# Reworked start-up order with DMA transposes for later row blocks, a deferred queue for the pooling vector ops, and a relocated warm-up tile

A Trainium2 kernel in raw Bass for eight cores, reviewed for correctness before it was run.

## The reference

~~~python
import math
import jax, jax.numpy as jnp
from jax import lax
import numpy as np
D_MODEL = 1024
BATCH = 4
SEQ = 4096
DEPTH = 1
N_META = 16
CONV_WIDTH = D_MODEL
CONV_KERNEL = 31
POOL_WIDTH = D_MODEL
POOL_WINDOWS = (2, 4, 8, 16)
N_POOL_GROUPS = len(POOL_WINDOWS)
POOL_GROUP_DIM = POOL_WIDTH // N_POOL_GROUPS
N_BRANCHES = 2
D_FF = int(math.ceil(8 * D_MODEL / 3 / 256) * 256)
D_IN = 2 * CONV_WIDTH + POOL_WIDTH + N_BRANCHES * D_MODEL
RMS_EPS = 1e-6
LN_EPS = 1e-5
kernel_name = "hybrid_conv_pool_gated_encoder_block"
def rms_norm(x, g):
    xf = x.astype(jnp.float32)
    y = xf * lax.rsqrt(jnp.mean(xf * xf, axis=-1, keepdims=True) + RMS_EPS)
    return (y * g.astype(jnp.float32)).astype(x.dtype)
def layer_norm(x, g, b):
    xf = x.astype(jnp.float32)
    mu = jnp.mean(xf, axis=-1, keepdims=True)
    xc = xf - mu
    var = jnp.mean(xc * xc, axis=-1, keepdims=True)
    y = xc * lax.rsqrt(var + LN_EPS)
    return (y * g.astype(jnp.float32) + b.astype(jnp.float32)).astype(x.dtype)
def conformer_conv(a_val, a_gate, w_dw, b_dw, ln_g, ln_b, w_conv_out):
    a = a_val * jax.nn.sigmoid(a_gate)
    pad = CONV_KERNEL // 2
    a = lax.conv_general_dilated(
        a, w_dw[:, None, :].astype(a.dtype),
        window_strides=(1,), padding=[(pad, pad)],
        dimension_numbers=("NWC", "WIO", "NWC"),
        feature_group_count=a.shape[-1]) + b_dw
    a = jax.nn.silu(layer_norm(a, ln_g, ln_b))
    return a @ w_conv_out
def multi_scale_pool(p, w_pool, pool_scale, w_pool_out):
    B, T, C = p.shape
    pf = p.astype(jnp.float32)
    cs = jnp.concatenate([jnp.zeros((B, 1, C), jnp.float32), jnp.cumsum(pf, axis=1)], axis=1)
    t = jnp.arange(T)
    outs = []
    for k, w in enumerate(POOL_WINDOWS):
        left = w // 2
        right = w - 1 - left
        lo = jnp.clip(t - left, 0, T)
        hi = jnp.clip(t + right + 1, 0, T)
        sl = slice(k * POOL_GROUP_DIM, (k + 1) * POOL_GROUP_DIM)
        csg = cs[..., sl]
        s = jnp.take(csg, hi, axis=1) - jnp.take(csg, lo, axis=1)
        cnt = (hi - lo).astype(jnp.float32)[None, :, None]
        outs.append(s / cnt - pf[..., sl])
    m = jnp.stack(outs, axis=2).astype(p.dtype)
    m = jnp.einsum("btgc,gcd->btgd", m, w_pool).reshape(B, T, C)
    return (m * pool_scale) @ w_pool_out
def setup_inputs(seed: int = 0) -> dict:
    key = jax.random.key(seed)
    ks = jax.random.split(key, 24)
    f32 = jnp.float32
    L, D = DEPTH, D_MODEL
    def nrm(k, shape, fan_in):
        return jax.random.normal(k, shape, f32) * (fan_in ** -0.5)
    def gain(k, shape):
        return 1.0 + 0.05 * jax.random.normal(k, shape, f32)
    return {
        "x": jax.random.normal(ks[0], (BATCH, SEQ, D), f32),
        "meta_tokens": jax.random.normal(ks[1], (N_META, D), f32),
        "g_mix": gain(ks[2], (L, D)),
        "w_in": nrm(ks[3], (L, D, D_IN), D),
        "b_gate": 0.02 * jax.random.normal(ks[4], (L, N_BRANCHES * D), f32),
        "w_dw": nrm(ks[5], (L, CONV_KERNEL, CONV_WIDTH), CONV_KERNEL),
        "b_dw": 0.02 * jax.random.normal(ks[6], (L, CONV_WIDTH), f32),
        "ln_g": gain(ks[7], (L, CONV_WIDTH)),
        "ln_b": 0.02 * jax.random.normal(ks[8], (L, CONV_WIDTH), f32),
        "w_conv_out": nrm(ks[9], (L, CONV_WIDTH, D), CONV_WIDTH),
        "w_pool": nrm(ks[10], (L, N_POOL_GROUPS, POOL_GROUP_DIM, POOL_GROUP_DIM), POOL_GROUP_DIM),
        "pool_scale": gain(ks[11], (L, POOL_WIDTH)),
        "w_pool_out": nrm(ks[12], (L, POOL_WIDTH, D), POOL_WIDTH),
        "w_o": nrm(ks[13], (L, D, D), D),
        "g_ffn": gain(ks[14], (L, D)),
        "w_ffn_gate": nrm(ks[15], (L, D, D_FF), D),
        "w_ffn_up": nrm(ks[16], (L, D, D_FF), D),
        "w_ffn_down": nrm(ks[17], (L, D_FF, D), D_FF),
        "g_final": gain(ks[18], (D,)),
    }
def reference(x, meta_tokens, g_mix, w_in, b_gate, w_dw, b_dw, ln_g, ln_b, w_conv_out,
              w_pool, pool_scale, w_pool_out, w_o, g_ffn, w_ffn_gate, w_ffn_up,
              w_ffn_down, g_final):
    B = x.shape[0]
    meta = jnp.broadcast_to(meta_tokens[None].astype(x.dtype), (B, N_META, D_MODEL))
    h = jnp.concatenate([meta, x], axis=1)
    c1 = CONV_WIDTH
    c2 = 2 * CONV_WIDTH
    c3 = c2 + POOL_WIDTH
    c4 = c3 + D_MODEL
    for l in range(DEPTH):
        u = rms_norm(h, g_mix[l])
        z = u @ w_in[l]
        gates = jax.nn.sigmoid(z[..., c3:] + b_gate[l])
        y_conv = conformer_conv(z[..., :c1], z[..., c1:c2], w_dw[l], b_dw[l],
                                ln_g[l], ln_b[l], w_conv_out[l])
        y_pool = multi_scale_pool(z[..., c2:c3], w_pool[l], pool_scale[l], w_pool_out[l])
        merged = gates[..., :D_MODEL] * y_conv + gates[..., D_MODEL:] * y_pool
        h = h + merged @ w_o[l]
        v = rms_norm(h, g_ffn[l])
        f = jax.nn.silu(v @ w_ffn_gate[l]) * (v @ w_ffn_up[l])
        h = h + f @ w_ffn_down[l]
    h = rms_norm(h, g_final)
    return h[:, N_META:, :]
~~~

## The kernel before

This version passed the check below.

~~~python
import numpy as np
import ml_dtypes
import concourse.bass as bass
import concourse.mybir as mybir
from concourse.bass_utils import run_bass_kernel_spmd
F32 = mybir.dt.float32
BF16 = mybir.dt.bfloat16
ALU = mybir.AluOpType
AF = mybir.ActivationFunctionType
D = 1024
KC = 8
SEQ = 4096
BATCH = 4
NMETA = 16
DFF = 2816
NFC = DFF // 128
NCORES = 8
TOK = 2048
TT = 1024
NT = TOK // TT
NB = TT // 512
HALO = 15
EXT = TT + 2 * HALO + 2
REPW = EXT - 3
EXTP = 1056
XROWS = TOK + EXT - TT
WINS = (2, 4, 8, 16)
RMS_EPS = 1e-6
LN_EPS = 1e-5
GRAN = 64
PSUM_G0 = 10_000_000
RING = 21
UNIT = 1024
PC_BGA, PC_BGB, PC_BDW, PC_LNG, PC_LNB, PC_PSC = 0, 8, 16, 24, 32, 40
PC_COLS = 48
P1_STEPS = ["v0", "v1", "p6", "v2", "p7", "c0", "v3", "c1", "w3", "p4", "v4", "c2", "p5", "v5", "c3", "w2",
            "p2", "v6", "c4", "v7", "c5", "p3", "w1", "p0", "c6", "w0", "p1", "c7"]
P2_STEPS = ["G0", "G1", "P0", "P1", "G2", "P2", "G3", "Y0.0", "Y1.0", "Y2.0", "Y0.1", "Y1.1", "Y2.1", "P3", "Y3.0", "Y3.1"]
for _c in range(4, KC):
    P2_STEPS += [f"G{_c}", f"P{_c}", f"Y{_c}.0", f"Y{_c}.1"]
START = """L3 B0 T0 I4 L4 A1 E0d B1 T1 I4 L5 A2 E1d B2 T2 L6 A3 B3 E2d T3 A4 W1 G00 E3d L7 A5 W1 B4 T4 H00 A6 E4a B5 T5
V00 C0 A7 W1 E5d G01 B6 T6 H01 A8 W1 E6a B7 T7 V01 G10 E7d B8 T8 W2 H10 E8d G02 H02 V10 G11 H11 V02 R0 V11
G12 H12 V12 S0""".split()
def unit_order():
    names = []
    for st in P1_STEPS:
        c = st[1:]
        if st[0] == "v":
            names += [f"val{c}", f"gate{c}"]
        elif st[0] == "p":
            names.append(f"pool{c}")
        elif st[0] == "c":
            names.append(f"cl{c}")
        elif st[0] == "w":
            names += [f"pr{2 * int(c)}", f"pr{2 * int(c) + 1}"]
    for st in P2_STEPS:
        c = st[1:].split(".")[0]
        if st[0] == "G":
            names += [f"gA{c}", f"gB{c}"]
        elif st[0] == "Y" and f"co{c}" not in names:
            names.append(f"co{c}")
    names += [f"wo{k}" for k in range(KC)]
    for f in range(NFC):
        names += [f"fg{f}", f"fu{f}"]
    names += [f"fd{h}_{t}" for h in range(2) for t in range(NFC // 2)]
    return names
UNITS = unit_order()
NU = len(UNITS)
class Prod:
    def __init__(self, sem, inc):
        self.sem = sem
        self.inc = inc
        self.count = 0
class Rec(Prod):
    def __init__(self, name, sem, is_pe=False):
        super().__init__(sem, 1)
        self.name = name
        self.is_pe = is_pe
        self.ops = []
        self.waited = {}
class Sched:
    def __init__(self, nc):
        self.nc = nc
        self.bases = {}
        self.lw = {}
        self.rd = {}
        self.gcache = {}
    def gran(self, ap):
        name = ap.tensor.name
        if name not in self.bases:
            return ()
        key = (name, ap.offset, tuple(ap.ap), str(ap.dtype))
        g = self.gcache.get(key)
        if g is not None:
            return g
        base = self.bases[name]
        esz = mybir.dt.size(ap.dtype)
        dims = [(int(s), int(c)) for (s, c) in list(ap.ap)[1:]]
        if not dims:
            dims = [(1, 1)]
        ls, lc = dims[-1]
        outer = dims[:-1]
        span = ((lc - 1) * abs(ls) + 1) * esz if ls != 0 else esz
        pitch, parts = int(ap.ap[0][0]), int(ap.ap[0][1])
        p0, free = (int(ap.offset) // pitch, int(ap.offset) % pitch) if pitch > 0 else (0, int(ap.offset))
        groups = range(p0 // 32, (p0 + parts - 1) // 32 + 1)
        offs = [free * esz]
        for (s, c) in outer:
            if s == 0 or c == 1:
                continue
            offs = [o + i * s * esz for o in offs for i in range(c)]
        gs = set()
        for o in offs:
            lo = (base + o)
            hi = lo + span
            gs.update(4 * t + q for t in range(lo // GRAN, (hi - 1) // GRAN + 1) for q in groups)
        g = frozenset(gs)
        self.gcache[key] = g
        return g
    def _deps(self, rg, wg, prod, val):
        deps = {}
        def upd(p, v):
            if deps.get(p, 0) < v:
                deps[p] = v
        lw, rd = self.lw, self.rd
        for g in rg:
            w = lw.get(g)
            if w is not None:
                upd(*w)
        for g in wg:
            w = lw.get(g)
            if w is not None:
                upd(*w)
            r = rd.get(g)
            if r:
                for p, v in r.items():
                    upd(p, v)
        for g in rg:
            r = rd.get(g)
            if r is None:
                rd[g] = {prod: val}
            else:
                r[prod] = val
        for g in wg:
            lw[g] = (prod, val)
            rd[g] = None
        return deps
    def _waits(self, rec, deps):
        for p, v in deps.items():
            if p is rec:
                if rec.is_pe:
                    continue
                assert v <= rec.count, "self-dependency on unsignaled op"
            if rec.waited.get(p, 0) >= v:
                continue
            rec.waited[p] = v
            rec.ops.append(("wait", p.sem, v))
    def _sets(self, reads, writes, xr, xw):
        rg = set(xr)
        for a in reads:
            rg.update(self.gran(a))
        wg = set(xw)
        for a in writes:
            wg.update(self.gran(a))
        return rg, wg
    def op(self, rec, fn, reads, writes, signal=True, xr=(), xw=()):
        rg, wg = self._sets(reads, writes, xr, xw)
        deps = self._deps(rg, wg, rec, rec.count + 1)
        self._waits(rec, deps)
        rec.ops.append(("ins", fn, signal))
        if signal:
            rec.count += 1
    def dma(self, rec, dsem, out_ap, in_ap, xr=(), xw=(), val=None):
        rg, wg = self._sets([in_ap], [out_ap], xr, xw)
        if val is None:
            val = dsem.count + 16
        deps = self._deps(rg, wg, dsem, val)
        self._waits(rec, deps)
        rec.ops.append(("dma", out_ap, in_ap, dsem.sem))
        dsem.count += 16
    def wait_prod(self, rec, prod):
        if prod.count > 0 and rec.waited.get(prod, 0) < prod.count:
            rec.waited[prod] = prod.count
            rec.ops.append(("wait", prod.sem, prod.count))
def replay(e, rec):
    for o in rec.ops:
        if o[0] == "wait":
            e.wait_ge(o[1], o[2])
        elif o[0] == "ins":
            r = o[1](e)
            if o[2]:
                r.then_inc(rec.sem, 1)
        else:
            e.dma_start(out=o[1], in_=o[2]).then_inc(o[3], 16)
def build_nc():
    nc = bass.Bass("TRN2", target_bir_lowering=False)
    S = Sched(nc)
    xe = nc.dram_tensor("xe", [XROWS, D], F32, kind="ExternalInput")
    wst = nc.dram_tensor("wst", [NU, 128, UNIT], F32, kind="ExternalInput")
    wp_d = nc.dram_tensor("wpt", [4, 128, 512], F32, kind="ExternalInput")
    pc_d = nc.dram_tensor("pc", [128, PC_COLS], F32, kind="ExternalInput")
    gb_d = nc.dram_tensor("gb", [128, 3 * D], F32, kind="ExternalInput")
    id_d = nc.dram_tensor("ident", [128, 128], BF16, kind="ExternalInput")
    ic_d = nc.dram_tensor("invc", [128, 32], F32, kind="ExternalInput")
    out_d = nc.dram_tensor("out", [TOK, D], F32, kind="ExternalOutput")
    base0 = (nc.sbuf_base + 63) // 64 * 64
    top = nc.sbuf_top
    def alloc_at(name, shape, dt, off):
        t = nc.alloc_sbuf_tensor_at(name, list(shape), dt, offset=off)
        S.bases[t.name] = off
        return t
    class Area:
        def __init__(self, start, end):
            self.cur = start
            self.end = end
        def get(self, name, shape, dt):
            size = int(np.prod(shape[1:])) * mybir.dt.size(dt)
            off = self.cur
            self.cur += (size + 63) // 64 * 64
            assert self.cur <= self.end, (name, self.cur, self.end)
            return alloc_at(name, shape, dt, off)
    fix = Area(base0, top)
    ring = [fix.get(f"wr{i}", [128, UNIT], BF16) for i in range(RING)]
    wpf = fix.get("wpf", [128, KC, D], BF16)
    uT = fix.get("uT", [128, KC, EXTP], BF16)
    gb = fix.get("gb_s", [128, 3, D], F32)
    pc = fix.get("pc_s", [128, PC_COLS], F32)
    ident = fix.get("ident_s", [128, 128], BF16)
    ones = fix.get("ones_s", [128, 128], F32)
    nhalf = fix.get("nhalf_s", [128, 16], F32)
    hsum = fix.get("hsum", [128, 16], F32)
    cA = fix.get("cA", [128, KC, 32], BF16)
    cP = fix.get("cP", [128, KC, 32], F32)
    lnst = fix.get("lnst", [128, 32], F32)
    invc = fix.get("invc_s", [128, 32], F32)
    NST = 6
    stats = fix.get("stats", [128, NST, 16], F32)
    tmp8 = fix.get("tmp8", [128, 16], F32)
    R0 = fix.cur
    NUB = 4
    ff = Area(R0, top)
    h1 = [ff.get(f"h1_{s}", [128, D], F32) for s in range(8)]
    vT = ff.get("vT", [128, KC, TT], BF16)
    f_start = ff.cur
    fT = ff.get("fT", [128, NFC, TT], BF16)
    f_end = ff.cur
    sgf = [ff.get(f"sgf{i}", [128, 512], F32) for i in range(2)]
    s_end = ff.cur
    xt = [ff.get(f"xt{i}", [128, D], F32) for i in range(3)]
    ub_start = ff.cur
    ub = [ff.get(f"ub{i}", [128, D], BF16) for i in range(NUB)]
    sqj = ff.get("sqj", [128, D], BF16)
    m0 = Area(R0, f_start)
    d_sb = m0.get("d_sb", [128, KC, NB, 512], F32)
    m2T = m0.get("m2T", [128, KC, TT], BF16)
    actT = alloc_at("actT", [128, KC, NB, 1024], BF16, R0)
    m1 = Area(f_start, f_end)
    aT = [m1.get(f"aT{i}", [128, EXTP], BF16) for i in range(3)]
    m1d = Area(ub_start, ub_start + NUB * 2048 + 2048)
    rep = [(m1 if i < 2 else m1d).get(f"rep{i}", [128, 4, EXTP], BF16) for i in range(3)]
    wpt = [m1.get(f"wpt{i}", [128, 512], F32) for i in range(2)]
    wps = [m1.get(f"wps{i}", [128, 512], BF16) for i in range(4)]
    s1 = m1.get("s1", [128, EXTP], F32)
    s2 = m1.get("s2", [128, EXTP], F32)
    psb = m1.get("psb", [128, EXTP], F32)
    m1b = Area(f_end, s_end)
    sg = [m1b.get(f"sg{i}", [128, 512], F32) for i in range(2)]
    m1c = Area(s_end, s_end + 12288)
    acc_s = m1c.get("acc_s", [128, NB, 512], F32)
    acc_q = m1c.get("acc_q", [128, NB, 512], F32)
    sq = [m1c.get(f"sq{i}", [128, 512], F32) for i in range(2)]
    m2 = Area(f_start, s_end)
    mergedT = m2.get("mergedT", [128, KC, TT], BF16)
    m2b = Area(ub_start, ub_start + NUB * 2048)
    sgA = [(m2 if i < 6 else m2b).get(f"sgA{i}", [128, 512], F32) for i in range(8)]
    sgB = [(m2 if i < 6 else m2b).get(f"sgB{i}", [128, 512], F32) for i in range(8)]
    tn = [m2.get(f"tn{i}", [128, 512], F32) for i in range(4)]
    psum = []
    for i in range(8):
        t = nc.alloc_psum_tensor(f"ps{i}", [128, 512], F32)
        S.bases[t.name] = PSUM_G0 * GRAN + i * 2048
        psum.append(t)
    psum_bf = [p.bitcast(BF16) for p in psum]
    bank = [0]
    def nb():
        b = bank[0]
        bank[0] = (b + 1) % 8
        return b
    def sem(name):
        return nc.alloc_semaphore(name)
    PE = Rec("pe", sem("s_pe"), is_pe=True)
    ACT = Rec("act", sem("s_act"))
    DVE = Rec("dve", sem("s_dve"))
    POOL = Rec("pool", sem("s_pool"))
    SP = Rec("sp", sem("s_sp"))
    gb_sem = [Prod(sem(f"d_gb{i}"), 16) for i in range(3)]
    tr_sem = [Prod(sem(f"d_tr{i}"), 16) for i in range(17)]
    wpt_sem = [Prod(sem(f"d_wpt{i}"), 16) for i in range(2)]
    cst = [Prod(sem(f"d_cst{i}"), 16) for i in range(3)]
    ring_sem = [Prod(sem(f"d_wr{i}"), 16) for i in range(RING)]
    xt_sem = [Prod(sem(f"d_xt{i}"), 16) for i in range(3)]
    xh_sem = [Prod(sem(f"d_xh{i}"), 16) for i in range(8)]
    out_sem = [Prod(sem(f"d_out{i}"), 16) for i in range(9)]
    rep_sem = [Prod(sem(f"d_rep{i}"), 16) for i in range(3)]
    def pcc(col, c):
        return pc[:, col + c:col + c + 1]
    seq = [n for i in range(NT) for n in range(NU) if i == 0 or not UNITS[n].startswith("pr")]
    wstate = {"next": 0, "li": 0, "freed": 0, "lead": 8}
    def load_next():
        li = wstate["next"]
        n = seq[li]
        S.dma(POOL, ring_sem[li % RING], ring[li % RING][:], wst.ap()[n])
        wstate["next"] = li + 1
    def prefetch(limit=None):
        end = min(len(seq), wstate["freed"] + RING)
        if limit is not None:
            end = min(end, wstate["next"] + limit)
        while wstate["next"] < end:
            load_next()
    def take(name):
        li = wstate["li"]
        assert UNITS[seq[li]] == name, (UNITS[seq[li]], name)
        assert li < wstate["next"], name
        wstate["li"] = li + 1
        return ring[li % RING]
    def rel(k=1):
        wstate["freed"] += k
        if wstate["lead"] < RING:
            S._waits(POOL, {PE: PE.count})
        room = wstate["li"] + wstate["lead"] - wstate["next"]
        if room > 0:
            prefetch(min(room, k + 1))
    stat_i = [0]
    def stat_slot():
        i = stat_i[0]
        stat_i[0] = (i + 1) % NST
        return stats[:, i, :]
    def mm(out, lhsT, rhs, start, stop, signal):
        S.op(PE, lambda e: e.matmul(out, lhsT=lhsT, rhs=rhs, start=start, stop=stop),
             [lhsT, rhs], [out], signal=signal)
    def mm8(bk, w, rhs_of, n, cc=0):
        for k in range(KC):
            mm(psum[bk][:, 0:n], w[:, k * 128:(k + 1) * 128], rhs_of(k), k == 0, k == KC - 1, k == KC - 1)
    def rms_rstd(src, n):
        st = stat_slot()
        ms, rs, me = st[0:n, 0:1], st[0:n, 1:2], st[0:n, 2:3]
        S.op(ACT, lambda e: e.activation(out=sqj[0:n, :], in_=src, func=AF.Square, scale=1.0 / 32.0, accum_out=ms),
             [src], [sqj[0:n, :], ms])
        S.op(DVE, lambda e: e.tensor_scalar(out=me, in0=ms, scalar1=RMS_EPS, scalar2=None, op0=ALU.add), [ms], [me])
        S.op(POOL, lambda e: e.tensor_tensor(out=rs, in0=me, in1=nhalf[0:n, 0:1], op=ALU.pow), [me, nhalf[0:n, 0:1]], [rs])
        return rs
    def norm_chain(src, n, gidx, q):
        norm_scale(src, n, gidx, q, rms_rstd(src, n))
    def norm_scale(src, n, gidx, q, rs):
        u = ub[q][0:n, :]
        g_ap = gb[0:n, gidx, :]
        S.op(DVE, lambda e: e.scalar_tensor_tensor(out=u, in0=src, scalar=rs, in1=g_ap, op0=ALU.mult, op1=ALU.mult),
             [src, rs, g_ap], [u])
    def transpose_mm(n, q):
        b = nb()
        pb = psum_bf[b]
        idn = ident[0:n, 0:n]
        for k in range(KC):
            o = pb[:, k * 128:k * 128 + n]
            i_ = ub[q][0:n, k * 128:(k + 1) * 128]
            S.op(PE, lambda e, o=o, i_=i_: e.transpose(out=o, in_=i_, identity=idn), [i_, idn], [o],
                 signal=(k == KC - 1))
        return b
    def transpose_evict(n, dstT, col0, b, eng=None):
        pb = psum_bf[b]
        src3 = pb[:].rearrange("p (k c) -> p k c", k=KC)[:, :, 0:n]
        dst3 = dstT[:, :, col0:col0 + n]
        if eng is DVE:
            S.op(DVE, lambda e: e.tensor_copy(out=dst3, in_=src3), [src3], [dst3])
        else:
            S.op(ACT, lambda e: e.activation(out=dst3, in_=src3, func=AF.Copy), [src3], [dst3])
    def xbar_transpose(rec, dsem, out_ap, in_ap):
        rg, wg = S._sets([in_ap], [out_ap], (), ())
        S._waits(rec, S._deps(rg, wg, dsem, dsem.count + 16))
        dsem.count += 16
        rec.ops.append(("ins", lambda e: e.dma_start_transpose(out_ap, in_ap).then_inc(dsem.sem, 16), False))
    def norm_transpose(n, dstT, col0, q, eng=None):
        transpose_evict(n, dstT, col0, transpose_mm(n, q), eng)
    TSUBS = [[(r, min(128, EXT - r)) for r in range(0, EXT, 128)], [(32 + r, 128) for r in range(0, TT, 128)]]
    SUBS = TSUBS[0]
    xbuf = {}
    def s0_load(i, idx):
        r, n = TSUBS[i][idx]
        row0 = i * TT + r
        if i == 0 and idx < 8:
            buf, sm = h1[idx], xh_sem[idx]
        else:
            buf, sm = xt[idx % 3], xt_sem[idx % 3]
        xbuf[(i, idx)] = buf
        S.dma(SP, sm, buf[0:n, :], xe.ap()[row0:row0 + n, :])
    def s0_chain(i, idx):
        r, n = TSUBS[i][idx]
        norm_chain(xbuf[(i, idx)][0:n, :], n, 0, idx % NUB)
    def s0_transpose(i, idx):
        r, n = TSUBS[i][idx]
        xbar_transpose(SP, tr_sem[idx], uT[:, :, r:r + n], ub[idx % NUB][0:n, :])
    TCOLS = [[(0, 352), (352, 352), (704, 352)], [(32, 512), (544, 512)]]
    ct = [0]
    def carry(o, i_):
        S.op(DVE, lambda e: e.tensor_copy(out=o, in_=i_), [i_], [o])
    vg_w = {}
    def half_mm(c, bi, w):
        if c not in vg_w:
            vg_w[c] = (take(f"val{c}"), take(f"gate{c}"))
        c0, n = TCOLS[ct[0]][bi]
        bk = nb()
        mm8(bk, vg_w[c][w], lambda k: uT[:, k, c0:c0 + n], n)
        return bk
    def vg_mm(c, bi):
        if bi == 0:
            vg_w.pop(c, None)
        bg = half_mm(c, bi, 1)
        return half_mm(c, bi, 0), bg
    def vg_evict(c, bi, banks):
        bv, bg = banks
        c0, n = TCOLS[ct[0]][bi]
        sgo = sg[bi % 2][:, 0:n]
        pgi, pvi = psum[bg][:, 0:n], psum[bv][:, 0:n]
        ao = aT[c % 3][:, c0:c0 + n]
        S.op(ACT, lambda e: e.activation(out=sgo, in_=pgi, func=AF.Tanh, scale=0.5), [pgi], [sgo])
        S.op(DVE, lambda e: e.scalar_tensor_tensor(out=ao, in0=sgo, scalar=1.0, in1=pvi, op0=ALU.add, op1=ALU.mult),
             [pvi, sgo], [ao])
    def vg_block(c, bi):
        vg_evict(c, bi, vg_mm(c, bi))
    def im2col(c):
        at = aT[c % 3]
        if ct[0] == 0:
            carry(cA[:, c, :], at[:, TT:EXT])
        else:
            carry(at[:, 0:EXT - TT], cA[:, c, :])
        st = c % 3
        tot = rep_sem[st].count + 16 * 16
        for s_ in range(4):
            for j in range(4):
                o = rep[st][32 * s_:32 * s_ + 32, j, 0:REPW]
                i_ = aT[c % 3][32 * j:32 * j + 32, s_:s_ + REPW]
                S.dma(SP, rep_sem[st], o, i_, val=tot)
    def vg_done(c):
        rel(2)
        im2col(c)
    def conv(c):
        st = c % 3
        bia = pcc(PC_BDW, c)
        cl = take(f"cl{c}")
        for b in range(NB):
            bc = nb()
            for q in range(8):
                for j in range(4):
                    o = psum[bc][32 * j:32 * j + 32, :]
                    lt = cl[:, (j * 8 + q) * 32:(j * 8 + q + 1) * 32]
                    r_ = rep[st][:, j, b * 512 + 4 * q:b * 512 + 4 * q + 512]
                    S.op(PE, lambda e, o=o, lt=lt, r_=r_, q=q, j=j: e.matmul(
                        o, lhsT=lt, rhs=r_, start=(q == 0), stop=(q == 7), tile_position=(0, 32 * j)),
                        [lt, r_], [o], signal=(q == 7 and j == 3))
            dso, pci = d_sb[:, c, b, :], psum[bc][:]
            S.op(ACT, lambda e, dso=dso, pci=pci: e.activation(out=dso, in_=pci, func=AF.Identity, bias=bia, scale=0.5),
                 [pci, bia], [dso])
            sqo = acc_q[:, b, :] if c == 0 else sq[b][:]
            S.op(ACT, lambda e, dso=dso, sqo=sqo: e.activation(out=sqo, in_=dso, func=AF.Square), [dso], [sqo])
            if c > 0:
                a_s, a_q = acc_s[:, b, :], acc_q[:, b, :]
                p_s = d_sb[:, 0, b, :] if c == 1 else a_s
                S.op(DVE, lambda e, a_s=a_s, p_s=p_s, dso=dso: e.tensor_tensor(out=a_s, in0=p_s, in1=dso, op=ALU.add),
                     [p_s, dso], [a_s])
                S.op(DVE, lambda e, a_q=a_q, sqo=sqo: e.tensor_tensor(out=a_q, in0=a_q, in1=sqo, op=ALU.add),
                     [a_q, sqo], [a_q])
        rel(1)
    def poolcols(i, c):
        wp = take(f"pool{c}")
        for (c0, n) in TCOLS[i]:
            bp = nb()
            mm8(bp, wp, lambda k: uT[:, k, c0:c0 + n], n)
            po, pi_ = psb[:, c0:c0 + n], psum[bp][:, 0:n]
            S.op(ACT, lambda e, po=po, pi_=pi_: e.activation(out=po, in_=pi_, func=AF.Copy), [pi_], [po])
        if i == 0:
            carry(cP[:, c, :], psb[:, TT:EXT])
        else:
            carry(psb[:, 0:EXT - TT], cP[:, c, :])
        rel(1)
        g = c // 2
        w = WINS[g]
        srcb, width = psb, EXT
        step, tgl = 1, 0
        while step < w:
            dstb = (s1, s2)[tgl]
            nw = width - step
            a0, a1, do = srcb[:, 0:nw], srcb[:, step:step + nw], dstb[:, 0:nw]
            S.op(DVE, lambda e, do=do, a0=a0, a1=a1: e.tensor_tensor(out=do, in0=a0, in1=a1, op=ALU.add), [a0, a1], [do])
            srcb, width = dstb, nw
            step *= 2
            tgl ^= 1
        off = HALO - w // 2
        Sw, pm = srcb[:, off:off + TT], psb[:, HALO:HALO + TT]
        mo = m2T[:, c, :]
        S.op(DVE, lambda e: e.scalar_tensor_tensor(out=mo, in0=Sw, scalar=1.0 / w, in1=pm, op0=ALU.mult, op1=ALU.subtract),
             [Sw, pm], [mo])
        if i == NT - 1:
            Sw8 = srcb[:, off + TT - 8:off + TT]
            ic8 = invc[:, g * 8:(g + 1) * 8]
            p8 = psb[:, HALO + TT - 8:HALO + TT]
            t8 = tmp8[:, 0:8]
            mo8 = m2T[:, c, TT - 8:TT]
            S.op(DVE, lambda e: e.tensor_tensor(out=t8, in0=Sw8, in1=ic8, op=ALU.mult), [Sw8, ic8], [t8])
            S.op(DVE, lambda e: e.tensor_tensor(out=mo8, in0=t8, in1=p8, op=ALU.subtract), [t8, p8], [mo8])
    def wp_load(g):
        S.dma(SP, wpt_sem[g % 2], wpt[g % 2][:], wp_d.ap()[g])
    def wp_scale(g):
        for k in range(2):
            so, si, sc = wps[g][:, k * 256:(k + 1) * 256], wpt[g % 2][:, k * 256:(k + 1) * 256], pcc(PC_PSC, 2 * g + k)
            S.op(DVE, lambda e, so=so, si=si, sc=sc: e.tensor_scalar(out=so, in0=si, scalar1=sc, scalar2=None, op0=ALU.mult),
                 [si, sc], [so])
    def wpool(g):
        rows = [take(f"pr{2 * g + k}") for k in range(2)]
        for cc in range(2):
            for h in range(2):
                bw = nb()
                for k in range(2):
                    mm(psum[bw][:], wps[g][:, k * 256 + cc * 128:k * 256 + cc * 128 + 128],
                       rows[k][:, h * 512:(h + 1) * 512], k == 0, k == 1, k == 1)
                wo_, wi = wpf[:, 2 * g + cc, h * 512:(h + 1) * 512], psum[bw][:]
                S.op(ACT, lambda e, wo_=wo_, wi=wi: e.activation(out=wo_, in_=wi, func=AF.Copy), [wi], [wo_])
        rel(2)
    def ln_sums(b):
        bk = nb()
        for w, acc in ((0, acc_s), (1, acc_q)):
            for j in range(4):
                o = psum[bk][:, w * 4 + j:w * 4 + j + 1]
                mm(o, acc[:, b, j * 128:j * 128 + 128], ones[:, 0:1], True, True, w == 1 and j == 3)
        mean4, msq4, rstd4 = (lnst[:, b * 16 + 4 * k:b * 16 + 4 * k + 4] for k in range(3))
        ps4, pq4 = psum[bk][:, 0:4], psum[bk][:, 4:8]
        S.op(DVE, lambda e: e.tensor_scalar(out=mean4, in0=ps4, scalar1=1.0 / D, scalar2=None, op0=ALU.mult), [ps4], [mean4])
        S.op(DVE, lambda e: e.tensor_tensor(out=msq4, in0=mean4, in1=mean4, op=ALU.mult), [mean4], [msq4])
        S.op(DVE, lambda e: e.scalar_tensor_tensor(out=msq4, in0=pq4, scalar=1.0 / D, in1=msq4, op0=ALU.mult, op1=ALU.subtract),
             [pq4, msq4], [msq4])
        S.op(DVE, lambda e: e.tensor_scalar(out=msq4, in0=msq4, scalar1=LN_EPS, scalar2=None, op0=ALU.add), [msq4], [msq4])
        S.op(POOL, lambda e: e.tensor_tensor(out=rstd4, in0=msq4, in1=nhalf[:, 0:4], op=ALU.pow), [msq4, nhalf[:]], [rstd4])
    def ln_spread(b, w):
        src = lnst[:, b * 16 + 8 * w:b * 16 + 8 * w + 4]
        dg = tn[w * 2 + b][:]
        o3 = dg.rearrange("p (j t) -> p j t", j=4)
        i0 = ident[:].unsqueeze(1).to_broadcast([128, 4, 128])
        i1 = src.unsqueeze(2).to_broadcast([128, 4, 128])
        S.op(DVE, lambda e: e.tensor_tensor(out=o3, in0=i0, in1=i1, op=ALU.mult), [ident[:], src], [dg])
    def ln_bcast(b, w):
        bm = nb()
        dg = tn[w * 2 + b][:]
        mm(psum[bm][:], ones[:], dg, True, True, True)
        dst, pmi = (acc_s, acc_q)[w][:, b, :], psum[bm][:]
        S.op(ACT, lambda e: e.activation(out=dst, in_=pmi, func=AF.Copy), [pmi], [dst])
    ti = [0]
    lnq = []
    def ln_chunk(c, b):
        mean, rstd = acc_s[:, b, :], acc_q[:, b, :]
        t = tn[ti[0] % 4][:]
        ti[0] += 1
        dso, ao = d_sb[:, c, b, :], actT[:, c, b, 0:512]
        lg, lb = pcc(PC_LNG, c), pcc(PC_LNB, c)
        S.op(DVE, lambda e: e.tensor_tensor(out=t, in0=dso, in1=mean, op=ALU.subtract), [dso, mean], [t])
        S.op(DVE, lambda e: e.tensor_tensor(out=t, in0=t, in1=rstd, op=ALU.mult), [t, rstd], [t])
        S.op(ACT, lambda e: e.activation(out=ao, in_=t, func=AF.Silu, bias=lb, scale=lg), [t, lg, lb], [ao])
    def ln_step():
        if lnq:
            c, b = lnq.pop(0)
            ln_chunk(c, b)
    ln_plan = {
        (0, 0): (lambda: ln_sums(0),),
        (0, 1): (lambda: ln_sums(1),),
        (0, 2): (lambda: ln_spread(0, 0), lambda: ln_spread(0, 1)),
        (0, 3): (lambda: ln_bcast(0, 0), lambda: ln_spread(1, 0), lambda: ln_spread(1, 1)),
        (1, 0): (lambda: ln_bcast(0, 1), lambda: lnq.extend((k, 0) for k in range(KC))),
        (1, 1): (lambda: ln_bcast(1, 0),),
        (1, 2): (lambda: ln_bcast(1, 1), lambda: lnq.extend((k, 1) for k in range(KC))),
    }
    def gates(c):
        wa, wb = take(f"gA{c}"), take(f"gB{c}")
        g = 0
        for b in range(NB):
            c0 = HALO + b * 512
            for w, dst, col in ((wa, sgA, PC_BGA), (wb, sgB, PC_BGB)):
                bk = nb()
                mm8(bk, w, lambda k: uT[:, k, c0:c0 + 512], 512)
                o, p_, bia = dst[(c % 4) * 2 + b][:], psum[bk][:], pcc(col, c)
                S.op(ACT, lambda e, o=o, p_=p_, bia=bia: e.activation(out=o, in_=p_, func=AF.Tanh, bias=bia, scale=0.5),
                     [p_, bia], [o])
                for fn in ln_plan.get((c, g), ()):
                    fn()
                ln_step()
                g += 1
        rel(2)
    def pool_out(c):
        for b in range(NB):
            bk = nb()
            for k in range(KC):
                mm(psum[bk][:], wpf[:, k, c * 128:(c + 1) * 128], m2T[:, k, b * 512:(b + 1) * 512], k == 0, k == KC - 1, k == KC - 1)
            t, p_ = sgB[(c % 4) * 2 + b][:], psum[bk][:]
            S.op(DVE, lambda e, t=t, p_=p_: e.scalar_tensor_tensor(out=t, in0=t, scalar=1.0, in1=p_, op0=ALU.add, op1=ALU.mult),
                 [p_, t], [t])
            ln_step()
    co_w = {}
    def conv_out(c, b):
        if b == 0:
            co_w[c] = take(f"co{c}")
        w = co_w[c]
        bk = nb()
        mm8(bk, w, lambda k: actT[:, k, b, 0:512], 512)
        ta, tb, p_ = sgA[(c % 4) * 2 + b][:], sgB[(c % 4) * 2 + b][:], psum[bk][:]
        mo = mergedT[:, c, b * 512:(b + 1) * 512]
        S.op(DVE, lambda e: e.scalar_tensor_tensor(out=ta, in0=ta, scalar=1.0, in1=p_, op0=ALU.add, op1=ALU.mult), [ta, p_], [ta])
        S.op(DVE, lambda e: e.tensor_tensor(out=mo, in0=ta, in1=tb, op=ALU.add), [ta, tb], [mo])
        ln_step()
    def xres_load(i, s):
        r0 = i * TT + HALO + s * 128
        S.dma(SP, xt_sem[s % 3], xt[s % 3][:], xe.ap()[r0:r0 + 128, :])
    def wo_tile(i, s, wos):
        for h in range(2):
            bo = nb()
            for k in range(KC):
                mm(psum[bo][:], mergedT[:, k, s * 128:(s + 1) * 128], wos[k][:, h * 512:(h + 1) * 512],
                   k == 0, k == KC - 1, k == KC - 1 or (h == 1 and s == 7))
            ho, xi, poi = h1[s][:, h * 512:(h + 1) * 512], xt[s % 3][:, h * 512:(h + 1) * 512], psum[bo][:]
            S.op(DVE, lambda e, ho=ho, xi=xi, poi=poi: e.scalar_tensor_tensor(out=ho, in0=poi, scalar=0.5, in1=xi,
                                                                              op0=ALU.mult, op1=ALU.add), [poi, xi], [ho])
        if s + 3 < 8:
            xres_load(i, s + 3)
    def v_transpose(s):
        xbar_transpose(SP, tr_sem[9 + s], vT[:, :, s * 128:(s + 1) * 128], ub[s % NUB][:])
    ff_w = {}
    fi = [0]
    def ffn(f, b):
        if b == 0:
            ff_w[f] = (take(f"fg{f}"), take(f"fu{f}"))
        wg, wu = ff_w[f]
        bg, bu = nb(), nb()
        mm8(bg, wg, lambda k: vT[:, k, b * 512:(b + 1) * 512], 512)
        mm8(bu, wu, lambda k: vT[:, k, b * 512:(b + 1) * 512], 512)
        so, pgi, pui = sgf[fi[0] % 2][:], psum[bg][:], psum[bu][:]
        fi[0] += 1
        fo = fT[:, f, b * 512:(b + 1) * 512]
        S.op(ACT, lambda e: e.activation(out=so, in_=pgi, func=AF.Silu), [pgi], [so])
        S.op(DVE, lambda e: e.tensor_tensor(out=fo, in0=pui, in1=so, op=ALU.mult), [pui, so], [fo])
        if b == NB - 1:
            rel(2)
    def down(i, h):
        wd = []
        for s in range(8):
            bd = nb()
            for jf in range(NFC):
                t, j = jf // 2, jf % 2
                if s == 0 and j == 0:
                    wd.append(take(f"fd{h}_{t}"))
                last_use = s == 7 and j == 1
                mm(psum[bd][:], fT[:, jf, s * 128:(s + 1) * 128], wd[t][:, j * 512:(j + 1) * 512],
                   jf == 0, jf == NFC - 1, jf == NFC - 1 or last_use)
                if last_use and h == 0:
                    rel(1)
            ho, pdi = h1[s][:, h * 512:(h + 1) * 512], psum[bd][:]
            S.op(DVE, lambda e, ho=ho, pdi=pdi: e.tensor_tensor(out=ho, in0=pdi, in1=ho, op=ALU.add), [pdi, ho], [ho])
            sh = hsum[:, 2 * s + h:2 * s + h + 1]
            S.op(ACT, lambda e, ho=ho, sh=sh: e.activation(out=sqj[:, 0:512], in_=ho, func=AF.Square, scale=1.0 / 32.0,
                                                           accum_out=sh), [ho], [sqj[:, 0:512], sh])
            if h == 1:
                st = stat_slot()
                me, rs = st[:, 0:1], st[:, 1:2]
                s0_, s1_ = hsum[:, 2 * s:2 * s + 1], hsum[:, 2 * s + 1:2 * s + 2]
                S.op(DVE, lambda e, me=me, s0_=s0_, s1_=s1_: e.scalar_tensor_tensor(
                    out=me, in0=s0_, scalar=RMS_EPS, in1=s1_, op0=ALU.add, op1=ALU.add), [s0_, s1_], [me])
                S.op(POOL, lambda e, me=me, rs=rs: e.tensor_tensor(out=rs, in0=me, in1=nhalf[:, 0:1], op=ALU.pow),
                     [me, nhalf[:, 0:1]], [rs])
                r0 = i * TT + s * 128
                parts = 2 if (s == 7 and i == NT - 1) else 1
                w_ = D // parts
                for p_ in range(parts):
                    hs, gf = h1[s][:, p_ * w_:(p_ + 1) * w_], gb[:, 2, p_ * w_:(p_ + 1) * w_]
                    S.op(DVE, lambda e, hs=hs, rs=rs, gf=gf: e.scalar_tensor_tensor(out=hs, in0=hs, scalar=rs, in1=gf,
                                                                                    op0=ALU.mult, op1=ALU.mult), [hs, rs, gf], [hs])
                    S.dma((ACT, SP)[p_], (out_sem[s], out_sem[8])[p_], out_d.ap()[r0:r0 + 128, p_ * w_:(p_ + 1) * w_], hs)
        if h == 1:
            rel(NFC // 2)
    def run_p1(i, steps):
        for st in steps:
            k = int(st[1:])
            if st[0] == "v":
                for bi in range(len(TCOLS[i])):
                    vg_block(k, bi)
                vg_done(k)
            elif st[0] == "p":
                poolcols(i, k)
            elif st[0] == "c":
                conv(k)
            elif i == 0:
                wpool(k)
    zt = alloc_at("zt", [128, 512], BF16, f_start)
    grow = alloc_at("grow", [1, D], F32, f_start + 1024)
    g_sem = Prod(sem("d_grow"), 16)
    S.dma(SP, g_sem, grow[:], gb_d.ap()[0:1, 0:D])
    s0_load(0, 0)
    S.dma(SP, cst[0], ident[:], id_d.ap())
    s0_load(0, 1)
    s0_load(0, 2)
    s0_load(0, 8)
    S.op(POOL, lambda e: e.memset(zt[:], 0.0), [], [zt[:]])
    S.op(POOL, lambda e: e.memset(nhalf[:], -0.5), [], [nhalf[:]])
    S.op(POOL, lambda e: e.memset(ones[:], 1.0), [], [ones[:]])
    warm_i, warm_o = nhalf[:, 0:1], stats[:, 0, 3:4]
    S.op(ACT, lambda e: e.activation(out=warm_o, in_=warm_i, func=AF.Silu), [warm_i], [warm_o])
    S.wait_prod(POOL, xh_sem[0])
    prefetch(2)
    def idle_mm(k):
        b_ = nb()
        for j in range(k):
            mm(psum[b_][:], zt[:, 0:128], zt[:], True, True, j == k - 1)
    rs0 = {}
    def row_a(k):
        r, n = SUBS[k]
        rs0[k] = rms_rstd(xbuf[(0, k)][0:n, :], n)
    def row_b(k):
        r, n = SUBS[k]
        norm_scale(xbuf[(0, k)][0:n, :], n, 0, k % NUB, rs0[k])
    tb = {}
    def row_t(k):
        tb[k] = transpose_mm(SUBS[k][1], k % NUB)
    def row_e(k, eng):
        r, n = SUBS[k]
        transpose_evict(n, uT, r, tb[k], eng)
    idle_mm(2)
    gbp = []
    for h in range(2):
        b_ = nb()
        g_i, g_p = grow[:, h * 512:(h + 1) * 512], psum[b_][:]
        mm(g_p, ones[0:1, :], g_i, True, True, True)
        gbp.append(g_p)
    for h in range(2):
        g_p, g_o = gbp[h], gb[:, 0, h * 512:(h + 1) * 512]
        S.op(DVE, lambda e, g_o=g_o, g_p=g_p: e.tensor_copy(out=g_o, in_=g_p), [g_p], [g_o])
        if h == 0:
            row_a(0)
    vb = {}
    for st in START:
        k = int(st[1])
        if st[0] == "L":
            S.wait_prod(SP, xh_sem[k - 3])
            s0_load(0, k)
        elif st[0] == "C":
            S.dma(SP, cst[1], pc[:], pc_d.ap())
            wp_load(3)
            wp_load(2)
        elif st[0] == "S":
            wp_scale(3)
            wp_scale(2)
            wp_load(1)
            wp_load(0)
        elif st[0] == "W":
            prefetch(k)
        elif st[0] == "G":
            vb[st] = half_mm(k, int(st[2]), 1)
        elif st[0] == "H":
            vb[st] = half_mm(k, int(st[2]), 0)
        elif st[0] == "V":
            vg_evict(k, int(st[2]), (vb["H" + st[1:]], vb["G" + st[1:]]))
        elif st[0] == "I":
            idle_mm(int(st[1:]))
        elif st[0] == "R":
            im2col(k)
        elif st[0] == "E":
            row_e(k, DVE if st[2] == "d" else ACT)
        else:
            {"A": row_a, "B": row_b, "T": row_t}[st[0]](k)
    for i in range(NT):
        ct[0] = i
        if i == 0:
            rel(2)
            im2col(1)
            rel(2)
        else:
            run_p1(i, P1_STEPS[:2])
        for st in P1_STEPS[2:]:
            run_p1(i, [st])
            if i == 0 and st == "c0":
                wp_scale(1)
                wp_scale(0)
            if i == 0 and st == "c3":
                wstate["lead"] = RING
        if i == 0:
            S.dma(SP, cst[2], invc[:], ic_d.ap())
            S.dma(SP, gb_sem[1], gb[:, 1, :], gb_d.ap()[:, D:2 * D])
            S.dma(SP, gb_sem[2], gb[:, 2, :], gb_d.ap()[:, 2 * D:3 * D])
        if i == 0:
            hb = pc[:, PC_BGA:PC_BGA + 16]
            S.op(DVE, lambda e: e.tensor_scalar(out=hb, in0=hb, scalar1=0.5, scalar2=None, op0=ALU.mult), [hb], [hb])
        for st in P2_STEPS:
            c = int(st[1])
            if st[0] == "G":
                gates(c)
            elif st[0] == "P":
                pool_out(c)
            else:
                conv_out(c, int(st[3]))
                if st[3] == "1":
                    rel(1)
            if st == "Y2.1":
                for s in range(3):
                    xres_load(i, s)
        assert not lnq
        wos = [take(f"wo{k}") for k in range(KC)]
        prs = None
        for s in range(8):
            wo_tile(i, s, wos)
            if s >= 1:
                norm_scale(h1[s - 1][:], 128, 1, (s - 1) % NUB, prs)
            prs = rms_rstd(h1[s][:], 128)
            if 1 <= s <= 6:
                v_transpose(s - 1)
        norm_scale(h1[7][:], 128, 1, 7 % NUB, prs)
        rel(8)
        ffn(0, 0)
        norm_transpose(128, vT, 6 * 128, 6 % NUB)
        ffn(1, 0)
        norm_transpose(128, vT, 7 * 128, 7 % NUB)
        ffn(2, 0)
        ffn(0, 1)
        ffn(1, 1)
        ffn(2, 1)
        nxt = i + 1 < NT
        if nxt:
            carry(uT[:, :, 0:EXT - TT], uT[:, :, TT:EXT])
            s0_load(i + 1, 0)
            s0_load(i + 1, 1)
            s0_load(i + 1, 2)
            s0_chain(i + 1, 0)
        for f in range(3, NFC):
            ffn(f, 0)
            ffn(f, 1)
            idx = (f - 3) // 2
            if nxt and f % 2 == 0 and idx < 8:
                if idx + 1 < 8:
                    s0_chain(i + 1, idx + 1)
                s0_transpose(i + 1, idx)
                if idx + 3 < 8:
                    s0_load(i + 1, idx + 3)
        down(i, 0)
        down(i, 1)
    for q in range(9):
        S.wait_prod(ACT, out_sem[q])
    with nc.Block() as block:
        @block.tensor
        def _(e):
            replay(e, PE)
        @block.scalar
        def _(e):
            replay(e, ACT)
        @block.vector
        def _(e):
            replay(e, DVE)
        @block.gpsimd
        def _(e):
            replay(e, POOL)
        @block.sync
        def _(e):
            replay(e, SP)
    return nc
def _weight_units(inputs):
    f32 = np.float32
    def sl(w, c0):
        return np.asarray(w, f32)[0][:, c0:c0 + 128].reshape(KC, 128, 128).transpose(1, 0, 2).reshape(128, UNIT)
    where = {"val": ("w_in", 0), "gate": ("w_in", D), "pool": ("w_in", 2 * D), "gA": ("w_in", 3 * D), "gB": ("w_in", 4 * D),
             "co": ("w_conv_out", 0), "fg": ("w_ffn_gate", 0), "fu": ("w_ffn_up", 0)}
    wst = np.zeros((NU, 128, UNIT), f32)
    wdw = np.asarray(inputs["w_dw"], f32)[0]
    wpad = np.concatenate([wdw, np.zeros((1, D), f32)], 0).reshape(8, 4, KC, 4, 32)
    for n, name in enumerate(UNITS):
        key = name.rstrip("0123456789")
        if name.startswith("fd"):
            h, t = (int(v) for v in name[2:].split("_"))
            rows = np.asarray(inputs["w_ffn_down"], f32)[0][256 * t:256 * t + 256, 512 * h:512 * h + 512]
            wst[n] = rows.reshape(2, 128, 512).transpose(1, 0, 2).reshape(128, UNIT)
            continue
        idx = int(name[len(key):])
        if key == "cl":
            blk = wpad[:, :, idx]
            for s_ in range(4):
                for ch in range(32):
                    wst[n].reshape(128, 4, 8, 32)[32 * s_ + ch, :, :, ch] = blk[:, s_, :, ch].T
        elif key == "pr":
            wst[n] = np.asarray(inputs["w_pool_out"], f32)[0][128 * idx:128 * idx + 128]
        elif key == "wo":
            wst[n] = np.asarray(inputs["w_o"], f32)[0][128 * idx:128 * idx + 128]
        else:
            w, c0 = where[key]
            wst[n] = sl(inputs[w], c0 + 128 * idx)
    return wst
def _host_inputs(inputs):
    f32 = np.float32
    x = np.asarray(inputs["x"], f32)
    meta = np.asarray(inputs["meta_tokens"], f32)
    def fm(v):
        return np.ascontiguousarray(np.asarray(v, f32).reshape(KC, 128).T)
    pc = np.zeros((128, PC_COLS), f32)
    bg = np.asarray(inputs["b_gate"], f32)[0]
    pc[:, PC_BGA:PC_BGA + 8] = fm(bg[:D])
    pc[:, PC_BGB:PC_BGB + 8] = fm(bg[D:])
    pc[:, PC_BDW:PC_BDW + 8] = fm(inputs["b_dw"][0])
    pc[:, PC_LNG:PC_LNG + 8] = fm(inputs["ln_g"][0])
    pc[:, PC_LNB:PC_LNB + 8] = fm(inputs["ln_b"][0])
    pc[:, PC_PSC:PC_PSC + 8] = fm(inputs["pool_scale"][0])
    gb = np.stack([np.asarray(inputs["g_mix"], f32)[0], np.asarray(inputs["g_ffn"], f32)[0],
                   np.asarray(inputs["g_final"], f32)], 0).reshape(1, 3 * D)
    gb = np.ascontiguousarray(np.broadcast_to(gb, (128, 3 * D)))
    ident = np.eye(128, dtype=ml_dtypes.bfloat16)
    T = SEQ + NMETA
    wpt = np.asarray(inputs["w_pool"], f32)[0].transpose(0, 2, 1).reshape(4, 2, 128, 256).transpose(0, 2, 1, 3).reshape(4, 128, 512)
    shared = {"wst": _weight_units(inputs), "wpt": np.ascontiguousarray(wpt), "pc": pc, "gb": gb, "ident": ident,}
    maps = []
    for core in range(NCORES):
        b, half = core // 2, core % 2
        xe = np.zeros((XROWS, D), f32)
        if half == 0:
            xe[0:HALO] = meta[NMETA - HALO:NMETA]
            xe[HALO:] = x[b, 0:TOK + HALO + 2]
        else:
            xe[0:HALO + TOK] = x[b, TOK - HALO:SEQ]
        invc = np.zeros((128, 32), f32)
        for g, w in enumerate(WINS):
            left = w // 2
            right = w - 1 - left
            for jj in range(8):
                if half == 0:
                    cnt = w
                else:
                    t = T - 8 + jj
                    cnt = min(t + right + 1, T) - max(t - left, 0)
                invc[:, g * 8 + jj] = 1.0 / cnt
        m = dict(shared)
        m["xe"] = xe
        m["invc"] = invc
        maps.append(m)
    return maps
_NC_CACHE = {}
def kernel(**inputs):
    maps = _host_inputs(inputs)
    if "nc" not in _NC_CACHE:
        _NC_CACHE["nc"] = build_nc()
    nc = _NC_CACHE["nc"]
    res = run_bass_kernel_spmd(nc, maps, core_ids=list(range(NCORES)))
    out = np.empty((BATCH, SEQ, D), np.float32)
    for core in range(NCORES):
        b, half = core // 2, core % 2
        out[b, half * TOK:(half + 1) * TOK] = res.results[core]["out"]
    return out
~~~

## The change

The start of the first token tile is reordered so that TensorE reaches the value/gate matmuls sooner. Row blocks 3 to 8 are now transposed by the DMA crossbar from the SP queue instead of by TensorE plus an eviction, and short idle matmuls keep the PE clock warm. The pooling window sums no longer go to VectorE in one burst. They wait in a queue and are emitted one or two at a time behind the gating and convolution evictions, so those evictions are not held up.

~~~diff
--- before.py
+++ after.py
@@ -37,11 +37,10 @@
             "p2", "v6", "c4", "v7", "c5", "p3", "w1", "p0", "c6", "w0", "p1", "c7"]
 P2_STEPS = ["G0", "G1", "P0", "P1", "G2", "P2", "G3", "Y0.0", "Y1.0", "Y2.0", "Y0.1", "Y1.1", "Y2.1", "P3", "Y3.0", "Y3.1"]
 for _c in range(4, KC):
     P2_STEPS += [f"G{_c}", f"P{_c}", f"Y{_c}.0", f"Y{_c}.1"]
-START = """L3 B0 T0 I4 L4 A1 E0d B1 T1 I4 L5 A2 E1d B2 T2 L6 A3 B3 E2d T3 A4 W1 G00 E3d L7 A5 W1 B4 T4 H00 A6 E4a B5 T5
-V00 C0 A7 W1 E5d G01 B6 T6 H01 A8 W1 E6a B7 T7 V01 G10 E7d B8 T8 W2 H10 E8d G02 H02 V10 G11 H11 V02 R0 V11
-G12 H12 V12 S0""".split()
+START = """L3 B0 T0 I4 L4 A1 E0d B1 T1 I4 L5 A2 E1d B2 T2 L6 A3 W1 E2d B3 X3 G00 A4 W1 H00 I4 B4 L7 X4 A5 B5 X5 V00 G10 A6 B6
+X6 H10 I4 A7 W1 B7 X7 V10 G01 A8 W1 B8 X8 H01 C0 G11 H11 V01 W1 G02 H02 V11 V02 R0 G12 H12 V12 S0""".split()
 def unit_order():
     names = []
     for st in P1_STEPS:
         c = st[1:]
@@ -402,8 +401,14 @@
     TCOLS = [[(0, 352), (352, 352), (704, 352)], [(32, 512), (544, 512)]]
     ct = [0]
     def carry(o, i_):
         S.op(DVE, lambda e: e.tensor_copy(out=o, in_=i_), [i_], [o])
+    pq = []
+    def later(*args):
+        pq.append(lambda: S.op(DVE, *args))
+    def pop(k=1):
+        for _ in range(min(k, len(pq))):
+            pq.pop(0)()
     vg_w = {}
     def half_mm(c, bi, w):
         if c not in vg_w:
             vg_w[c] = (take(f"val{c}"), take(f"gate{c}"))
@@ -424,8 +429,9 @@
         ao = aT[c % 3][:, c0:c0 + n]
         S.op(ACT, lambda e: e.activation(out=sgo, in_=pgi, func=AF.Tanh, scale=0.5), [pgi], [sgo])
         S.op(DVE, lambda e: e.scalar_tensor_tensor(out=ao, in0=sgo, scalar=1.0, in1=pvi, op0=ALU.add, op1=ALU.mult),
              [pvi, sgo], [ao])
+        pop(1 + ct[0])
     def vg_block(c, bi):
         vg_evict(c, bi, vg_mm(c, bi))
     def im2col(c):
         at = aT[c % 3]
@@ -468,10 +474,12 @@
                 S.op(DVE, lambda e, a_s=a_s, p_s=p_s, dso=dso: e.tensor_tensor(out=a_s, in0=p_s, in1=dso, op=ALU.add),
                      [p_s, dso], [a_s])
                 S.op(DVE, lambda e, a_q=a_q, sqo=sqo: e.tensor_tensor(out=a_q, in0=a_q, in1=sqo, op=ALU.add),
                      [a_q, sqo], [a_q])
+            pop()
         rel(1)
     def poolcols(i, c):
+        pop(len(pq))
         wp = take(f"pool{c}")
         for (c0, n) in TCOLS[i]:
             bp = nb()
             mm8(bp, wp, lambda k: uT[:, k, c0:c0 + n], n)
@@ -489,25 +497,25 @@
         while step < w:
             dstb = (s1, s2)[tgl]
             nw = width - step
             a0, a1, do = srcb[:, 0:nw], srcb[:, step:step + nw], dstb[:, 0:nw]
-            S.op(DVE, lambda e, do=do, a0=a0, a1=a1: e.tensor_tensor(out=do, in0=a0, in1=a1, op=ALU.add), [a0, a1], [do])
+            later(lambda e, do=do, a0=a0, a1=a1: e.tensor_tensor(out=do, in0=a0, in1=a1, op=ALU.add), [a0, a1], [do])
             srcb, width = dstb, nw
             step *= 2
             tgl ^= 1
         off = HALO - w // 2
         Sw, pm = srcb[:, off:off + TT], psb[:, HALO:HALO + TT]
         mo = m2T[:, c, :]
-        S.op(DVE, lambda e: e.scalar_tensor_tensor(out=mo, in0=Sw, scalar=1.0 / w, in1=pm, op0=ALU.mult, op1=ALU.subtract),
+        later(lambda e: e.scalar_tensor_tensor(out=mo, in0=Sw, scalar=1.0 / w, in1=pm, op0=ALU.mult, op1=ALU.subtract),
              [Sw, pm], [mo])
         if i == NT - 1:
             Sw8 = srcb[:, off + TT - 8:off + TT]
             ic8 = invc[:, g * 8:(g + 1) * 8]
             p8 = psb[:, HALO + TT - 8:HALO + TT]
             t8 = tmp8[:, 0:8]
             mo8 = m2T[:, c, TT - 8:TT]
-            S.op(DVE, lambda e: e.tensor_tensor(out=t8, in0=Sw8, in1=ic8, op=ALU.mult), [Sw8, ic8], [t8])
-            S.op(DVE, lambda e: e.tensor_tensor(out=mo8, in0=t8, in1=p8, op=ALU.subtract), [t8, p8], [mo8])
+            later(lambda e: e.tensor_tensor(out=t8, in0=Sw8, in1=ic8, op=ALU.mult), [Sw8, ic8], [t8])
+            later(lambda e: e.tensor_tensor(out=mo8, in0=t8, in1=p8, op=ALU.subtract), [t8, p8], [mo8])
     def wp_load(g):
         S.dma(SP, wpt_sem[g % 2], wpt[g % 2][:], wp_d.ap()[g])
     def wp_scale(g):
         for k in range(2):
@@ -693,9 +701,9 @@
             elif st[0] == "c":
                 conv(k)
             elif i == 0:
                 wpool(k)
-    zt = alloc_at("zt", [128, 512], BF16, f_start)
+    zt = alloc_at("zt", [128, 512], BF16, R0 + 32768)
     grow = alloc_at("grow", [1, D], F32, f_start + 1024)
     g_sem = Prod(sem("d_grow"), 16)
     S.dma(SP, g_sem, grow[:], gb_d.ap()[0:1, 0:D])
     s0_load(0, 0)
@@ -761,8 +769,11 @@
         elif st[0] == "H":
             vb[st] = half_mm(k, int(st[2]), 0)
         elif st[0] == "V":
             vg_evict(k, int(st[2]), (vb["H" + st[1:]], vb["G" + st[1:]]))
+        elif st[0] == "X":
+            r, n = SUBS[k]
+            xbar_transpose(SP, tr_sem[k], uT[:, :, r:r + n], ub[k % NUB][0:n, :])
         elif st[0] == "I":
             idle_mm(int(st[1:]))
         elif st[0] == "R":
             im2col(k)
@@ -784,8 +795,9 @@
                 wp_scale(1)
                 wp_scale(0)
             if i == 0 and st == "c3":
                 wstate["lead"] = RING
+        pop(len(pq))
         if i == 0:
             S.dma(SP, cst[2], invc[:], ic_d.ap())
             S.dma(SP, gb_sem[1], gb[:, 1, :], gb_d.ap()[:, D:2 * D])
             S.dma(SP, gb_sem[2], gb[:, 2, :], gb_d.ap()[:, 2 * D:3 * D])
~~~

## The check

The check is the build for the chip, then a run in the instruction-level simulator with its race detector on. The run must end, and the outputs must be finite and agree with the reference within bounds. The ways it can end:

A. it passes
B. a data race: two accesses to the same memory (SBUF, PSUM or DRAM) that nothing orders, a PSUM bank conflict among them
C. a semaphore race: a wait that different increments can meet, or an increment or clear that is not ordered with a wait and can change what the wait sees
D. deadlock or hang: instructions wait on each other for ever, whether the build finds the cycle, the simulator stops, or the run times out
E. NaN or inf turns up in an output or on the way
F. wrong values: finite, but they differ from the reference by more than the check allows
G. a read of memory that was never written or still holds another tile's data, or an access out of bounds
H. the build refuses the kernel: no space, an operand or instruction that the hardware rules do not allow, or a check of the builder such as low-precision accumulation
I. the chip stops the program with an error

## The review, before the run

The waits between tracked accesses come from `S._deps`, computed in trace order. The review therefore asks whether the new trace order is meaningful, whether aliased buffers stay intact, and whether counts hold.

**Deferred pool ops.**
- `later` stores `S.op(DVE, *args)`, so dependencies are computed when the op is popped. The danger is a trace step between queueing and popping that overwrites `psb`, `s1`, `s2` or `tmp8`, or reads `m2T`.
- Only `poolcols` writes the first four, and it begins with `pop(len(pq))`.
- `m2T` is first read by `pool_out`, after the `pop(len(pq))` that closes the P1 loop on each trip.
- FIFO order keeps `mo` before `mo8` and the `s1`/`s2` ping-pong intact.
- The carries stay immediate and precede their own queue entries. The loop lambdas bind `do`, `a0` and `a1`; the others close over one call's frame.
- None of these ops touches PSUM.

**PSUM banks in START.** A half-block must not lose its bank before its V step.
- Setup uses banks 0, 1, 2. T0=3, I4=4, T1=5, I4=6, T2=7.
- G00=0, H00=1, I4=2; V00 then reads 0 and 1.
- G10=3, H10=4, I4=5; V10 reads 3 and 4.
- G01=6, H01=7, G11=0, H11=1; V01 reads 6 and 7.
- G02=2, H02=3; V11 reads 0 and 1, V02 reads 2 and 3. G12=4, H12=5, then V12.
- No bank is retaken before its reader. All uses of a bank overlap at column 0, so the 64-byte tracker orders successive users.

**uT coverage.** G00 reads columns 0–351, from blocks 0–2, after `E2d`. G01 reads 352–703, blocks 2–5, after X5. G02 reads 704–1055, blocks 5–8, after X8. All 1056 columns are written. Block edges are 256-byte multiples and the row pitch is 2112 bytes, so no granule is shared between blocks.

**ub reuse.** X3 reads `ub[3]`, and B7 rewrites it after a wait on `tr_sem[3]`. X4 and B8 share `ub[0]` the same way. `rep[2]` aliases `ub`; `im2col(2)` makes SP wait on the outstanding transpose readers.

**tr_sem counts.** `tr_sem[3..7]` go to 16 in START and to 32 in the next tile's `s0_transpose`.
- SP has waited for 16 on each before reissuing: 4–7 at `im2col(2)`, and 3 through the write overlap at index 2.
- DVE's waits for 16 precede its later `ub` writes, on which SP waits. PE's waits precede its uT reads, on which SP also waits.
- `tr_sem[8]` fires once. There are 17 semaphores, so index 8 does not collide with `tr_sem[9 + s]`.

**Crossbar rules.** Every transpose issues from SP, so there is one stream. Data is bf16. Destination offsets and the 2112-byte pitch are multiples of 32 bytes. X8 has 32 input rows, a multiple of 16, and is the only shape the previous version did not exercise. The DMA-engines page of the Trainium skill permits it.

**zt.** Idle matmuls now follow V00, which writes `aT[0]` at `f_start`, so the old address would have been overwritten. `R0 + 32768` lies just past `h1` and `d_sb` (32768 bytes each), on the start of `m2T`/`vT`. The first write there is p0, long after START, and it is tracked. The POOL memset precedes all uses.

**Weight ring.** `prefetch(2)` plus two `W1` gives 4 before G10 takes units 2 and 3, so the assert holds exactly. START ends with `next`=7. `rel(2)` loads 3 and the second `rel(2)` loads 2, reaching 12. The old path also reached 12, so the rest of the load schedule is the same.

**Other order checks.** L7 precedes A7 and sits behind X3 on SP, which needs only B3. Stat slots repeat every six, and B0–B2 precede A6–A8. C0 still precedes S0 and the first convolution. Each wait points at an earlier trace item, so no cycle forms.

**Numerics.** The transposes move the same bf16 values, and the pool arithmetic is unchanged.

**Least trust:** the 32-row transpose in X8, for a builder or simulator restriction. Next is the concurrent X writes and PE reads on strided slices of uT. `v_transpose` beside `ffn(0, 0)` already had that pattern and passed.

A 0.89, B 0.03, C 0.01, D 0.01, E 0.005, F 0.02, G 0.01, H 0.02, I 0.005

Forecast: A

## The result

The version passed the check. It also gave the right result on a Trainium2 chip.

## An earlier try

An earlier version of this change read memory that it had not written, or went out of bounds:

~~~text
RuntimeError: Attempt to read data for sbuf tensor zt_143 (id: 106) accessed memory that's potentially conflicting with
  - aT0_101 (line 208, 
~~~

From that version to this one:

~~~diff
--- before.py
+++ after.py
@@ -702,7 +702,7 @@
                 conv(k)
             elif i == 0:
                 wpool(k)
-    zt = alloc_at("zt", [128, 512], BF16, f_start)
+    zt = alloc_at("zt", [128, 512], BF16, R0 + 32768)
     grow = alloc_at("grow", [1, D], F32, f_start + 1024)
     g_sem = Prod(sem("d_grow"), 16)
     S.dma(SP, g_sem, grow[:], gb_d.ap()[0:1, 0:D])
~~~

## Which parts matter

Each of these was run through the same check:

- the change without its part at lines 41 to 43 (from `START = """L3 B0 T0 I4 L4 A1 E0d B1 T1 I4 L5 A2 E1d B2 T2 L6 A3 B3 E2d`) of the kernel before: passed the check

## Why

**The warm-up tile.** The earlier try decides this place. With `zt` at `f_start`, it shares bytes 0–1023 with `aT[0]`, the first tile of `m1 = Area(f_start, f_end)`. V00 writes columns 0–351 of `aT[0]`, which are bytes 0–703. The new `START` has an `I4` after `H10`, later than V00, and its `idle_mm` reads all of `zt`. The tool refused that read and named `zt_143` and `aT0_101`. In the old `START` both `I4` steps came before V00.

This was not a missing wait. `zt` is registered through `alloc_at`, so the later idle read would have been ordered behind V00's write. It would simply have met another tensor's bytes. `R0 + 32768` is past `h1` and `d_sb` (32768 bytes each). It lies on the first 1024 bytes of `m2T`, which only `p0` writes in the first phase, after `START`.

**The deferred pool queue.** `later` delays the dependency computation until the op is popped. No step traced in between may therefore change an operand. The flush `pop(len(pq))` at the head of `poolcols` secures this.
- On trip 0, `p6` queues 4 adds and 1 subtract. `v2` has three blocks and pops one entry each, so 2 entries remain at `p7`. The last of them reads `psb`, which `p7` refills.
- On trip 1, 7 entries are queued and `v2` pops 4, so 3 remain.

Without this flush, `p6` would take its subtraction from `p7`'s data and give wrong values (not run).

The second flush, after the P1 loop, comes before `pool_out` reads `m2T`. On trip 0, `p1` queues 2 entries and `c7` pops both. On trip 1 it queues 4, so the `invc` pair remains. For that group w = 2, and its entries in `invc` are all 1/2, so the pair recomputes the same values. Dropping this flush alone might therefore not show in the output (not run).

**The transposes in START.** `xbar_transpose` goes through `S._deps`, so it waits for the norm that filled `ub`, and matmul readers of `uT` wait on `tr_sem[k]`. G01 reads columns 352–703 (blocks 2–5), and X5 comes before it. G02 reads 704–1055 (blocks 5–8), and X8 comes before it. With G01 traced ahead of X5, columns 640–703 would be read unwritten (not run). B7 and B8 rewrite `ub[3]` and `ub[0]` only after X3 and X4 in code order, and DVE waits on those semaphores.

**PSUM.** G00 and H00 hold banks 0 and 1, and V00 reads them before G11 and H11 take them again. G10 and H10 hold 3 and 4, and V10 reads them before H02 and G12. If an evict came after the retake, the tracker would order its read behind the wrong product (not run).

**The weight ring.** `prefetch(2)` and two `W1` make four units before G10 takes units 2 and 3. `START` ends with `next` at 7, and the two `rel(2)` calls bring it to 12.

**What the runs settle.** With the old `START` put back, the check still passed, so the queue, its flushes and the moved `zt` stand without the reorder. The earlier try shows that the reorder needs `zt` moved. No run shows the reorder without the queue, either flush removed, or any speed.

## On a chip

The version gave the right result on a Trainium2 chip, so nothing about its values is left to the simulator alone in that run. The DMA page of the Trainium skill warns that DMA transposes in flight from two descriptor streams can corrupt each other silently. The code issues every DMA transpose from SP, which keeps it to one stream.

## The review in hindsight

The review was right to forecast a pass. The step that bore most weight was on `zt`: "Idle matmuls now follow V00, which writes `aT[0]` at `f_start`, so the old address would have been overwritten." The earlier try failed in exactly that way, and the review reached it by setting the order of `START` against the aliased address. It then checked the new address against `h1`, `d_sb`, `m2T` and `vT`. A small imprecision is that only the `I4` after `H10` follows V00; the other three come before it.

On the pool queue it asked the correct question: what is traced between queueing and popping. It closed this with the two `pop(len(pq))` lines. It gave no counts of entries left at a flush. Those counts would have shown that the flush in `poolcols` carries the result, while the flush after the loop finds entries only on trip 1.

It put least trust in the 32-row transpose of X8. The build, the simulator and the chip accepted it.

## What to carry to other kernels

When a change moves a read later in a hand-ordered schedule, look up every tensor that shares its address and find the first write to those bytes. A tracker that works by address orders the two accesses but does not keep the old contents alive. When ops are put into a queue and their dependencies are computed at emission, list their operands. Then check that the queue is flushed before anything traced in between overwrites those operands or reads the results.
